# A change to a kernel

A Trainium2 kernel in raw Bass. Each change is traced through the code before it is run; then its result is given, and at the end why.

## The inputs

From the reference program:

~~~python
D_MODEL = 1024
BATCH = 1
SEQ = 1024
DEPTH = 1
CHUNK = 64
Q_BLOCK = 128
PLE_DIM = 256
D_FF = 4 * D_MODEL
EPS = 1e-6
GLA_HEADS = 4
GLA_DK = D_MODEL // 16
GLA_DV = D_MODEL // 8
GLA_GATE_RANK = 16
GLA_TAU = 16.0
GLA_WIDTH = GLA_HEADS * GLA_DV
MLA_HEADS = 8
MLA_NOPE = 64
MLA_ROPE = 32
MLA_V = 64
MLA_QK = MLA_NOPE + MLA_ROPE
MLA_Q_RANK = 256
MLA_KV_RANK = 128
MLA_WIDTH = MLA_HEADS * MLA_V
ROPE_THETA = 10000.0
D_MIX = GLA_WIDTH + MLA_WIDTH
IN_SPLITS = (GLA_HEADS * GLA_DK, GLA_HEADS * GLA_DK, GLA_WIDTH, GLA_GATE_RANK,
             GLA_WIDTH, MLA_Q_RANK, MLA_KV_RANK, MLA_ROPE)
D_IN = (GLA_HEADS * GLA_DK * 2 + GLA_WIDTH * 2 + GLA_GATE_RANK
        + MLA_Q_RANK + MLA_KV_RANK + MLA_ROPE)
CTX_LEN = 256
GRID_W = 64
N_MIXERS = 3
N_ATTN = (DEPTH + 2) // N_MIXERS
N_FNET = (DEPTH + 1) // N_MIXERS
N_RWKV = DEPTH // N_MIXERS
NORM_EPS = 1e-6
DA_HEADS = 8
DA_HEAD_DIM = D_MODEL // DA_HEADS // 2
ROPE_BASE = 10000.0
SUBLN_EPS = 1e-5
FN_GROUPS = 8
def setup_inputs(seed=0):
    out = dict(first_inputs(seed))
    for name, value in second_inputs(seed + 1).items():
        if name != "x":
            out[name + "_2"] = value
    return out
def setup_inputs(seed=0):
    import zlib
    import numpy as np
    out = dict(_drawn_inputs(seed))
    spreads = {}
    factors = {'gla_gate_b': 3.049,
     'mla_q_norm': 7.237,
     'mla_kv_norm': 3.843,
     'qk_norm_q': 6.832,
     'qk_norm_k': 6.745,
     'ple_norm': 4.795,
     'b_ple_gate': 4.874,
     'ctx_2': 8.0,
     'c_ctx_2': 7.507,
     'norm_gain_2': 8.0,
     'ada_b_2': 8.0,
     'final_gain_2': 7.722,
     'da_lam_q_2': 8.0,
     'da_lam_k_2': 8.0,
     'da_subln_gain_2': 22.15}
    for name, (base, spread) in spreads.items():
        noise = np.random.default_rng([zlib.crc32(name.encode()), seed]).standard_normal(out[name].shape)
        drawn = base * np.exp(spread * noise) if base else spread * noise
        out[name] = jnp.asarray(drawn.astype(out[name].dtype))
    for name, factor in factors.items():
        out[name] = (out[name] * factor).astype(out[name].dtype)
    return out
~~~

## The kernel

This version passes the check below. Parts that the changes do not touch are left out, as marked.

~~~python
from contextlib import ExitStack
import concourse.bass as bass
from concourse import mybir
F32 = mybir.dt.float32
F32R = mybir.dt.float32r
I32 = mybir.dt.int32
ALU = mybir.AluOpType
ACT = mybir.ActivationFunctionType
AX = mybir.AxisListType
P = 128
S = 1024
D = 1024
TT = S // P
KT = D // P
# ... lines 15 to 19 left out
GH, GDK, GDV, GR = 4, 64, 128, 16
MH, MNOPE, MROPE, MV, MQK = 8, 64, 32, 64, 96
MQR, MKVR = 256, 128
DH, DD = 8, 64
# ... lines 24 to 27 left out
class Tiles:
    def __init__(self):
        self.halves = [None, None]
    def __getitem__(self, at):
        rows, k, cols = at
        half, i = divmod(k, KT // 2)
        return self.halves[half][rows, i, cols]
class Chip:
# ... lines 36 to 46 left out
    def banks(self, name, ctx, n=8):
# ... lines 48 to 52 left out
    def renew_semaphores(self):
        nc, used = self.nc, self.used
        with nc.Block() as block:
            @block.gpsimd
            def _(pool):
                numbers = sorted(s.num for s in used)
                at = 0
                for i in range(1, len(numbers) + 1):
                    if i == len(numbers) or numbers[i] != numbers[i - 1] + 1:
                        nc.gpsimd.sem_clear(range(numbers[at], numbers[i - 1] + 1))
                        at = i
# ... lines 64 to 69 left out
    c.sums = c.sb("sums", [P, TT])
# ... lines 71 to 92 left out
    per = TT // HALVES
    return [([(c.H[:, t, :], load[t * P:(t + 1) * P, :] if load is not None else None)
              for t in range(h * per, (h + 1) * per)], gain, bias, (c.Xhi, c.Xlo), h * NCOL) for h in range(HALVES)]
def norm_transpose(nc, chip, name, parts):
    c = chip
    tiles = [x for part in parts for x in part[0]]
# ... lines 99 to 101 left out
    with ExitStack() as ctx:
# ... lines 103 to 108 left out
        banks = c.banks(f"{name}_ps", ctx)
# ... lines 110 to 118 left out
        def bank_of(n):
            h, k = divmod(n, KT)
            tile_list, gain, bias, out, at = parts[h]
            width = len(tile_list) * P
            return banks[n % 8][:, 0:width], k, slice(at, at + width), gain, bias, out
# ... lines 124 to 143 left out
        def _(pool):
            for h in range(len(parts)):
                cols = slice(first[h], first[h + 1])
# ... lines 147 to 194 left out
class Weights:
# ... lines 196 to 211 left out
    def load_chunk(self, sp, n):
# ... lines 213 to 215 left out
        at = 0
        for piece in (ap if isinstance(ap, list) else [ap]):
            w = piece.shape[1]
            sp.dma_start(self.stage[:, n % SLOTS, at:at + w], piece).then_inc(self.loaded[n % SLOTS], 16)
            at += w
# ... lines 221 to 265 left out
        banks = c.banks(f"{name}_ps", ctx)
# ... lines 267 to 323 left out
def latent_prepare(nc, chip, a, d):
# ... lines 325 to 328 left out
    with ExitStack() as ctx:
# ... lines 330 to 357 left out
        banks = c.banks("mp_ps", ctx)
# ... lines 359 to 375 left out
        def _(sp):
# ... lines 377 to 379 left out
            sp.dma_start(gq[:], a["qk_norm_q"].to_broadcast([P, MQK])).then_inc(loaded, 16)
            sp.dma_start(gk[:], a["qk_norm_k"].to_broadcast([P, MQK])).then_inc(loaded, 16)
            sp.dma_start(pos_i[:], a["positions"][0].rearrange("(t p) -> p t", p=P)).then_inc(loaded, 16)
            sp.dma_start(freq[:], a["inv_freq"].to_broadcast([P, 16])).then_inc(loaded, 16)
            for n, rows in enumerate(w_rows):
                sp.dma_start(w_f[:, n, 0:rows.shape[1]], rows).then_inc(wloaded[n], 16)
            for t in range(TT):
# ... lines 387 to 389 left out
                for q in range(2):
                    sp.wait_ge(lo_ready, 4 * t + 2 * (q + 1))
                    cols = slice(t * P, (t + 1) * P)
# ... lines 393 to 399 left out
        def _(pool):
# ... lines 401 to 406 left out
            for n, rows in enumerate(w_rows):
                w = rows.shape[1]
# ... lines 409 to 421 left out
        def _(act):
# ... lines 423 to 431 left out
            for n, rows in enumerate(w_rows):
                act.wait_ge(wloaded[n], 16)
                nc.scalar.activation(w_dst[n][0], w_f[:, n, 0:rows.shape[1]], ACT.Copy).then_inc(w_hi_ready, 1)
# ... lines 435 to 479 left out
        def _(dve):
# ... lines 481 to 488 left out
            step(nc.vector.tensor_tensor(ang[:], pos[:].unsqueeze(2).to_broadcast([P, TT, 16]),
                                         freq[:].unsqueeze(1).to_broadcast([P, TT, 16]), ALU.mult))
# ... lines 491 to 542 left out
            def norm_rope(t):
# ... lines 544 to 547 left out
                for g in range(2):
                    hs = slice(4 * g, 4 * g + 4)
                    nc.vector.tensor_tensor(nrm[:, b, 0, hs], bank[g][:, 0:QW].rearrange("p (h n) -> p h n", h=4),
                                            rs[:, 0, hs].unsqueeze(2).to_broadcast([P, 4, MQK]), ALU.mult)\
                        .then_inc(dve_step, 1)
                    nc.vector.tensor_tensor(nrm[:, b, 1, hs, 0:MNOPE],
                                            bank[2 + g][:].rearrange("p (h n) -> p h n", h=4)[:, :, 0:MNOPE],
                                            rs[:, 1, hs].unsqueeze(2).to_broadcast([P, 4, MNOPE]), ALU.mult)\
                        .then_inc(dve_step, 1)
                steps[0] += 4
                step(nc.vector.tensor_tensor(nrm[:, b, 1, :, MNOPE:],
                                             zc[:, t, 400:432].unsqueeze(1).to_broadcast([P, MH, MROPE]),
                                             rs[:, 1].unsqueeze(2).to_broadcast([P, MH, MROPE]), ALU.mult))
                for q, g in ((0, gq), (1, gk)):
                    x = nrm[:, b, q]
                    step(nc.vector.tensor_tensor(x, x, g[:].unsqueeze(1).to_broadcast([P, MH, MQK]), ALU.mult))
                    x1, x2 = x[:, :, 64:80], x[:, :, 80:96]
                    cs = cos[:, t].unsqueeze(1).to_broadcast([P, MH, 16])
                    sn = sin[:, t].unsqueeze(1).to_broadcast([P, MH, 16])
# ... lines 567 to 589 left out
        def _(pe):
# ... lines 591 to 599 left out
            def up(t):
                tok = slice(t * P, (t + 1) * P)
# ... lines 602 to 629 left out
def gated_linear_attention(nc, chip, a, d):
# ... lines 631 to 633 left out
    UNITS = [(h, p) for h in range(TT // CH) for p in range(GH // 2)]
# ... lines 635 to 638 left out
    BLOCKS = ([(0, 0, P, 0, P)] + [(1, at, 64, 0, 64) for at in range(0, P, 64)] +
              [(NQ - 1, at, 32, 0, 32) for at in range(0, P, 32)] + [(2, at, 16, 16, 16) for at in range(0, P, 32)])
    with ExitStack() as ctx:
# ... lines 642 to 651 left out
        causal = sb("causal", [P, P])
# ... lines 653 to 661 left out
        st = sb("st", [P, 4, P])
# ... lines 663 to 665 left out
        on = sb("on", [P, 2, CH, 2 * GDV])
        banks = c.banks("gla_ps", ctx)
# ... lines 668 to 684 left out
        scored, st_ready, st_used = sem("scored"), sem("st_ready"), sem("st_used")
# ... lines 686 to 692 left out
        def _(sp):
            first, second = slice(0, UT), slice(UT, S)
            for place, src, s in (
# ... lines 696 to 699 left out
                (causal[:], a["gla_causal"], mask_loaded),
                (v, d["gv"].rearrange("t p n -> p t n"), v_loaded),
                (gain[:], a["gla_out_norm"].to_broadcast([P, GDV]), gate_loaded),
# ... lines 703 to 712 left out
            for m in range(PIECES):
                g, half = divmod(m, 2)
                cols = slice(g * NCOL, (g + 1) * NCOL)
# ... lines 716 to 719 left out
                if half == 0:
                    if g >= 2:
                        store_row(g - 2)
                    sp.dma_start(ada_b[:, g % 2], a["ada_b_2"][:, cols].to_broadcast([2, NCOL]))\
# ... lines 724 to 729 left out
        def _(pool):
# ... lines 731 to 738 left out
            def prep(u, part):
# ... lines 740 to 742 left out
                if u >= 2 and part == 1:
                    pool.wait_ge(st_used, 2 * CH * (u - 1))
# ... lines 745 to 757 left out
            for n in range(CHUNKS):
                u, i = divmod(n, CH)
                if n < TT:
                    g = gate[:, n].rearrange("p (h n) -> p h n", h=GH)
                    nc.gpsimd.tensor_tensor(g, g, gain[:].unsqueeze(1).to_broadcast([P, GH, GDV]), ALU.mult)\
# ... lines 763 to 767 left out
        def _(act):
# ... lines 769 to 817 left out
                nc.scalar.activation(kdt[:, n % 2], banks[5][:, 0:P], ACT.Copy).then_inc(kdt_ready, 1)
            def square(n):
                act.wait_ge(st_used, 2 * (n + 1))
                if n:
                    act.wait_ge(o_summed, n)
                nc.scalar.activation(o_sq[:], banks[3 + n % 2][:, 0:2 * GDV], ACT.Square).then_inc(o_squared, 1)
            def out(u):
                h, p = UNITS[u]
                for i in range(2):
                    act.wait_ge(turned, 2 * u + i + 1)
                    nc.scalar.activation(c.Xhi[:, 2 * p + i, h * UT:(h + 1) * UT], banks[0][:], ACT.Copy)\
                        .then_inc(hi_ready, 1)
            for i in range(CH):
                prep(0, i)
            act.wait_ge(cond_loaded, 32)
            nc.scalar.activation(cond[:], cond_in[:], ACT.Silu).then_inc(cond_ready, 1)
            keys(0)
            for n in range(CHUNKS):
                u, i = divmod(n, CH)
                if u + 1 < len(UNITS):
                    prep(u + 1, i)
                if n + 1 < CHUNKS:
                    keys(n + 1)
                square(n)
                if i == 1 and u:
                    out(u - 1)
            out(len(UNITS) - 1)
        @block.vector
        def _(dve):
            steps = [0]
            def step(ins):
                steps[0] += 1
                ins.then_inc(dve_step, 1)
                dve.wait_ge(dve_step, steps[0])
            dve.wait_ge(loaded, 16 * 3)
            dve.wait_ge(ready0, 2)
            def difference(slot, block_len, ref, sign=1):
                bb = b[:].rearrange("p (n t) -> p n t", t=block_len)
                rr = bb[:, :, ref:ref + 1].to_broadcast([P, UT // block_len, block_len])
                o = diff[:, slot].rearrange("p (n t) -> p n t", t=block_len)
                return nc.vector.tensor_tensor(o, bb, rr, ALU.subtract) if sign > 0 else \
                    nc.vector.tensor_tensor(o, rr, bb, ALU.subtract)
            def prep(u, part):
                h, p = UNITS[u]
                qq = qT[:, p, h * UT:(h + 1) * UT]
                par = u % 2
                dve.wait_ge(qk_loaded[h], 32)
                def decayed(i, need, src):
                    dve.wait_ge(exp_ready, 7 * u + need)
                    nc.vector.tensor_tensor(qs[:, par, i], qq, src, ALU.mult).then_inc(q_used, 1)
                if part == 0:
                    dve.wait_ge(mag_ready, u + 1)
                    nc.vector.tensor_scalar(low[:], banks[0][:], gb[:, p:p + 1], 0.0, ALU.add, ALU.min)\
                        .then_inc(low_ready, 1)
                    dve.wait_ge(low_ready, u + 1)
                    dve.wait_ge(ln_ready, u + 1)
                    step(nc.vector.tensor_tensor(low[:], low[:], mag[:], ALU.subtract))
                    if u:
                        dve.wait_ge(exp_ready, 7 * u)
                    nc.vector.tensor_tensor_scan(b[:], reset[:], low[:], 0.0, ALU.mult, ALU.add).then_inc(b_ready, 1)
                    dve.wait_ge(b_ready, u + 1)
                    if u >= 2:
                        dve.wait_ge(st_used, 2 * CH * (u - 1))
                    difference(0, 2 * LEVELS[0], LEVELS[0] - 1).then_inc(diff_ready, 1)
                    difference(1, 2 * LEVELS[1], LEVELS[1] - 1).then_inc(diff_ready, 1)
                if part == 1:
                    decayed(0, 1, expo[:, 0])
                    difference(0, 2 * LEVELS[2], LEVELS[2] - 1).then_inc(diff_ready, 1)
                    decayed(1, 2, expo[:, 1])
                    step(difference(1, 16, 7))
                    nc.vector.tensor_scalar(diff[:, 1], diff[:, 1], 80.0 * TAU, -80.0 * TAU, ALU.min, ALU.max)\
                        .then_inc(diff_ready, 1)
                if part == 2:
                    decayed(2, 3, expo[:, 0])
                    difference(0, P, P - 1, -1).then_inc(diff_ready, 1)
                if part == 3:
                    decayed(3, 4, expo[:, 1])
                    dve.wait_ge(exp_ready, 7 * u + 6)
                    nc.vector.tensor_copy(dec[:, par], expo[:, 0].rearrange("p (c t) -> p c t", t=P)[:, :, P - 1])\
                        .then_inc(dve_step, 1)
                    steps[0] += 1
                    decayed(4, 6, expo[:, 0])
            def mask(n):
                for hd in range(2):
                    m = 2 * n + hd
                    dve.wait_ge(scored, m + 1)
                    if m >= 4:
                        dve.wait_ge(st_used, m - 3)
                    nc.vector.tensor_tensor(st[:, m % 4], banks[1 + m % 2][:, 0:P], causal[:], ALU.mult)\
                        .then_inc(st_ready, 1)
            def advance(n):
                u, i = divmod(n, CH)
                h, p = UNITS[u]
                dve.wait_ge(update_ready, n + 1)
                dve.wait_ge(st_used, 2 * (n + 1))
                for hd in range(2):
                    rows, cols = slice(64 * hd, 64 * hd + 64), slice(GDV * hd, GDV * (hd + 1))
                    last = nc.vector.scalar_tensor_tensor(
                        out=state[rows, p, cols], in0=state[rows, p, cols], scalar=dec[rows, u % 2, i:i + 1],
                        in1=banks[6][rows, cols], op0=ALU.mult, op1=ALU.add)
                last.then_inc(state_ready, 1)
                dve.wait_ge(o_squared, n + 1)
                if n:
                    dve.wait_ge(o_rstd, n)
                nc.vector.tensor_reduce(out=o_ss[:], in_=o_sq[:].rearrange("p (h n) -> p h n", h=2), op=ALU.add,
                                        axis=AX.X).then_inc(o_summed, 1)
            def finish(n):
                u, i = divmod(n, CH)
                h, p = UNITS[u]
                t = h * CH + i
                dve.wait_ge(gate_ready, t + 1)
                dve.wait_ge(o_rstd, n + 1)
                if i == 0 and u >= 2:
                    dve.wait_ge(turned, 2 * (u - 1))
                for hd in range(2):
                    cols = slice(GDV * hd, GDV * (hd + 1))
                    last = nc.vector.scalar_tensor_tensor(
                        out=on[:, u % 2, i, cols], in0=banks[3 + n % 2][:, cols], scalar=o_rs[:, n % 2, hd:hd + 1],
                        in1=gate[:, t, (2 * p + hd) * GDV:(2 * p + hd + 1) * GDV], op0=ALU.mult, op1=ALU.mult)
                last.then_inc(o_done, 1)
            def out(u):
                h, p = UNITS[u]
                for i in range(2):
                    dve.wait_ge(hi_ready, 2 * u + i + 1)
                    nc.vector.tensor_tensor(c.Xlo[:, 2 * p + i, h * UT:(h + 1) * UT], banks[0][:],
                                            c.Xhi[:, 2 * p + i, h * UT:(h + 1) * UT].bitcast(F32), ALU.subtract)\
                        .then_inc(lo_ready, 1)
            def row(g):
                dve.wait_ge(ada_w_used, 2 * (g + 1))
                dve.wait_ge(ada_b_loaded[g % 2], 16 * (g // 2 + 1))
                if g >= 2:
                    dve.wait_ge(ada_stored[g % 2], 16 * (g // 2))
                nc.vector.tensor_tensor(ada_row[:, g % 2], banks[7][0:2, :], ada_b[:, g % 2], ALU.add)\
                    .then_inc(ada_row_ready, 1)
            for i in range(CH):
                prep(0, i)
            dve.wait_ge(mask_loaded, 16)
            mask(0)
            for n in range(CHUNKS):
                u, i = divmod(n, CH)
                if n % 2 == 0 and 0 < n <= PIECES:
                    row(n // 2 - 1)
                if u + 1 < len(UNITS):
                    prep(u + 1, i)
                if n + 1 < CHUNKS:
                    mask(n + 1)
                if n:
                    finish(n - 1)
                advance(n)
                if i == 1 and u:
                    out(u - 1)
            finish(CHUNKS - 1)
            out(len(UNITS) - 1)
        @block.tensor
        def _(pe):
            pe.wait_ge(loaded, 16 * 3)
            for t in range(TT):
                last = nc.tensor.transpose(banks[t // 4][0:GR, (t % 4) * P:(t % 4 + 1) * P], glow[:, t, :], c.ident[:])
            last.then_inc(gl_turned, 1)
            pe.wait_ge(gl_ready, 2)
            pe.wait_ge(ready0, 2)
            def gates(u):
                h, p = UNITS[u]
                if u:
                    pe.wait_ge(low_ready, u)
                if u >= 3:
                    pe.wait_ge(lo_ready, 2 * (u - 2))
                nc.tensor.matmul(banks[0][:], w2[:, p * P:(p + 1) * P], glowT[:, h * UT:(h + 1) * UT],
                                 start=True, stop=True).then_inc(pre_ready, 1)
            def scores(n):
                u, i = divmod(n, CH)
                par = u % 2
                tok = slice(i * P, (i + 1) * P)
                if i == 0:
                    pe.wait_ge(q_used, 5 * (u + 1))
                    pe.wait_ge(k_used, 5 * (u + 1))
# ... lines 994 to 1010 stand in the diff
                t, par = h * CH + i, u % 2
                tok = slice(i * P, (i + 1) * P)
                vv = v[:, t, 2 * p * GDV:(2 * p + 2) * GDV]
                pe.wait_ge(kdt_ready, n + 1)
                if n:
                    pe.wait_ge(state_ready, n)
                nc.tensor.matmul(banks[6][:, 0:2 * GDV], kdt[:, n % 2], vv, start=True, stop=True)\
                    .then_inc(update_ready, 1)
                if n >= 2:
                    pe.wait_ge(o_done, n - 1)
                ob = banks[3 + n % 2]
                nc.tensor.matmul(ob[:, 0:2 * GDV], qs[:, par, NQ, tok], state[:, p], start=True, stop=True,
                                 skip_group_check=True)
                for hd in range(2):
                    m = 2 * n + hd
                    pe.wait_ge(st_ready, m + 1)
                    last = nc.tensor.matmul(ob[:, GDV * hd:GDV * (hd + 1)], st[:, m % 4],
                                            vv[:, GDV * hd:GDV * (hd + 1)], start=False, stop=True,
                                            skip_group_check=True)
                    last.then_inc(st_used, 1)
            def out(u):
                pe.wait_ge(o_done, (u + 1) * CH)
                ahead = min(u + 3, len(UNITS))
                pe.wait_ge(mag_ready, ahead)
                pe.wait_ge(low_ready, ahead)
                for hd in range(2):
                    if 2 * u + hd:
                        pe.wait_ge(lo_ready, 2 * u + hd)
                    for i in range(CH):
                        last = nc.tensor.transpose(banks[0][:, i * P:(i + 1) * P], on[:, u % 2, i, GDV * hd:GDV * (hd + 1)],
                                                   c.ident[:])
                    last.then_inc(turned, 1)
            def modulate(m):
                g, half = divmod(m, 2)
                if half == 0:
                    pe.wait_ge(cond_ready, 1)
                    if g:
                        pe.wait_ge(ada_row_ready, g)
                pe.wait_ge(ada_w_loaded[m % 4], 16 * (m // 4 + 1))
                for k in range(KT // 2):
                    last = nc.tensor.matmul(banks[7][0:2, :], cond[:, half * (KT // 2) + k, :], ada_w[:, m % 4, k],
                                            start=(half == 0 and k == 0), stop=(half == 1 and k == KT // 2 - 1))
                last.then_inc(ada_w_used, 1)
            gates(0)
            scores(0)
            pe.wait_ge(v_loaded, 16)
            for n in range(CHUNKS):
                u, i = divmod(n, CH)
                if i == 0 and u + 1 < len(UNITS):
                    gates(u + 1)
                if i == 3 or n + 1 == CHUNKS:
                    outputs(n)
                if n + 1 < CHUNKS:
                    scores(n + 1)
                if i != 3:
                    outputs(n)
                if n < PIECES:
                    modulate(n)
                if i == 1 and u:
                    out(u - 1)
            out(len(UNITS) - 1)
def latent_attention(nc, chip, a, d):
    c = chip
    HEADS_OUT = GH * GDV // P
    QT = S // P
    N = MH * QT
    first_chunk = []
    m = 0
    for n in range(N + 1):
        first_chunk.append(m)
        m += (n % QT) // 4 + 1
    with ExitStack() as ctx:
        sb = lambda n, s, dt=F32: c.sb("ma_" + n, s, dt, ctx=ctx)
        sem = lambda n: c.sem("ma_" + n, ctx)
        q_hi, q_lo = sb("q_hi", [MQK, 2, S], F32R), sb("q_lo", [MQK, 2, S], F32R)
        k_hi, k_lo = sb("k_hi", [MQK, 2, S], F32R), sb("k_lo", [MQK, 2, S], F32R)
        v = sb("v", [P, 2, TT, 2, MV], F32R)
        prob = sb("prob", [P, 3, S])
        diag = sb("diag", [P, 3, P])
        o_low = sb("o_low", [MV, NCOL])
        o_sum = sb("o_sum", [MV, NCOL])
        pT_hi, pT_lo = sb("pT_hi", [P, TT, NCOL], F32R), sb("pT_lo", [P, TT, NCOL], F32R)
        low_score, sums, inv = (sb(x, [P, 2]) for x in ("low_score", "sums", "inv"))
        mask_f = sb("mask_f", [1, 2, P])
        mask = sb("mask", [1, 2, P], F32R)
        scores = [ctx.enter_context(nc.psum_tensor(f"ma_scores{i}", [P, S], F32)) for i in range(2)]
        turn_bank = c.banks("ma_turn", ctx, 3)
        o_bank = c.banks("ma_o", ctx, 1)
        loaded = [sem(f"loaded{i}") for i in range(2)]
        mask_ready, scored, low_score_ready, exp_ready = (
            sem("mask_ready"), sem("scored"), sem("low_score_ready"), sem("exp_ready"))
        inv_ready, diag_ready, turned, hi_ready, lo_ready = (
            sem("inv_ready"), sem("diag_ready"), sem("turned"), sem("hi_ready"), sem("lo_ready"))
        x_loaded = sem("x_loaded")
        mod_scale = sb("mod_scale", [P, 2, KT])
        mod_loaded, mod_ready = sem("mod_loaded"), sem("mod_ready")
        o_ready, o_low_ready, o_sum_ready, o_hi, o_lo = (
            sem(x) for x in ("o_ready", "o_low_ready", "o_sum_ready", "o_hi", "o_lo"))
        block = ctx.enter_context(nc.Block())
        @block.sync
        def _(sp):
# ... lines 1112 to 1121 left out
            for i in range(2):
                for place, at in ((c.mod_bias[:, i], 0), (mod_scale[:, i], D)):
                    sp.dma_start(place, d["mod_row"][i, at:at + D].rearrange("(k p) -> p k", p=P)).then_inc(mod_loaded, 16)
# ... lines 1125 to 1132 left out
        def _(pe):
            pe.wait_ge(mask_ready, 4)
            def score(n):
# ... lines 1136 to 1141 left out
                q = slice(qt * P, (qt + 1) * P)
                keys = (qt + 1) * P
                for at in range(0, keys, NCOL):
                    end = min(at + NCOL, keys)
                    out = scores[n % 2][:, at:end]
                    nc.tensor.matmul(out, q_hi[:, s, q], k_hi[:, s, at:end], start=True, stop=False)
                    nc.tensor.matmul(out, q_hi[:, s, q], k_lo[:, s, at:end], start=False, stop=False)
                    last = nc.tensor.matmul(out, q_lo[:, s, q], k_hi[:, s, at:end], start=False, stop=True)
                last = nc.tensor.matmul(scores[n % 2][:, keys - P:keys], mask[:, 0], mask[:, 1], start=False,
                                        stop=True, skip_group_check=True)
                last.then_inc(scored, 1)
# ... lines 1153 to 1163 left out
            def values(m):
# ... lines 1165 to 1169 left out
                for j in range(n_k):
                    at = max(0, j - 4 * half) * P
                    both = v[:, h % 2, j].rearrange("p a v -> p (a v)")
                    nc.tensor.matmul(o_bank[0][:, at:], both, pT_hi[:, j, at:], start=(j == 0), stop=True,
                                     skip_group_check=True)
                    last = nc.tensor.matmul(o_bank[0][0:MV, at:], v[:, h % 2, j, 0], pT_lo[:, j, at:],
# ... lines 1176 to 1190 left out
        def _(act):
# ... lines 1192 to 1201 left out
            def high(n):
                qt = n % QT
                q = slice((qt % 4) * P, (qt % 4 + 1) * P)
# ... lines 1205 to 1211 left out
            def out(m):
# ... lines 1213 to 1218 left out
                rows = slice(64 * (h % 2), 64 * (h % 2) + 64)
                nc.scalar.activation(c.Xhi[rows, HEADS_OUT + h // 2, half * NCOL:(half + 1) * NCOL], o_sum[:],
# ... lines 1221 to 1231 left out
        def _(dve):
            def row_min(n):
                keys = (n % QT + 1) * P
                i = slice(n % 2, n % 2 + 1)
                dve.wait_ge(scored, n + 1)
                nc.vector.tensor_reduce(out=low_score[:, i], in_=scores[n % 2][:, 0:keys], op=ALU.min, axis=AX.X)\
                    .then_inc(low_score_ready, 1)
            def invert(n):
                i = slice(n % 2, n % 2 + 1)
# ... lines 1241 to 1244 left out
            def low(n):
                qt = n % QT
                q = slice((qt % 4) * P, (qt % 4 + 1) * P)
# ... lines 1248 to 1254 left out
            def out(m):
# ... lines 1256 to 1261 left out
                rows = slice(64 * (h % 2), 64 * (h % 2) + 64)
                cols = slice(half * NCOL, (half + 1) * NCOL)
                nc.vector.tensor_tensor(c.Xlo[rows, HEADS_OUT + h // 2, cols], o_sum[:],
                                        c.Xhi[rows, HEADS_OUT + h // 2, cols].bitcast(F32), ALU.subtract)\
# ... lines 1266 to 1284 left out
def project_into_residual(nc, chip, name, weights, gate=None):
    c = chip
    groups = [[weights[k * P:(k + 1) * P, n * NCOL:(n + 1) * NCOL] for k in range(KT)] for n in range(HALVES)]
    with ExitStack() as ctx:
# ... lines 1289 to 1297 left out
        banks = c.banks(f"{name}_ps", ctx)
# ... lines 1299 to 1319 left out
        def _(pe):
            for n, (g, t) in enumerate(outs):
                if n >= 8:
                    pe.wait_ge(added, n - 7)
                tok = slice(t * P, (t + 1) * P)
# ... lines 1325 to 1329 left out
        def _(dve):
            if gate is not None:
                dve.wait_ge(gate_loaded, 16)
            for n, (g, t) in enumerate(outs):
                cols = slice(g * NCOL, (g + 1) * NCOL)
# ... lines 1335 to 1341 left out
def mlp(nc, chip, a):
# ... lines 1343 to 1345 left out
    with ExitStack() as ctx:
# ... lines 1347 to 1361 left out
        def rows(n):
# ... lines 1363 to 1367 left out
            at = g * NCOL + j * P
            return a["w_mlp_down"][0, at:at + P, half * NCOL:(half + 1) * NCOL]
        @block.sync
        def _(sp):
            for n in range(G * 2 * KT):
                if n >= SLOTS:
                    sp.wait_ge(w_lo_ready, n - SLOTS + 1)
                sp.dma_start(stage[:, n % SLOTS], rows(n)).then_inc(loaded[n % SLOTS], 16)
# ... lines 1376 to 1418 left out
        def _(dve):
            for g in range(G):
# ... lines 1421 to 1430 left out
                for o in range(DOWN):
                    n = g * DOWN + o
                    t, half = divmod(o, HALVES)
                    cols = slice(half * NCOL, (half + 1) * NCOL)
# ... lines 1435 to 1438 left out
        def _(pe):
            for g in range(G):
# ... lines 1441 to 1450 left out
                for o in range(DOWN):
                    n = g * DOWN + o
                    t, half = divmod(o, HALVES)
                    tok = slice(t * P, (t + 1) * P)
# ... lines 1455 to 1466 left out
def ple(nc, chip, a):
# ... lines 1468 to 1471 left out
    for half in range(HALVES):
        cols = slice(half * NCOL, (half + 1) * NCOL)
        groups.append([proj[k * P:(k + 1) * P, cols] for k in range(PK)])
        groups.append([gate_w[k * P:(k + 1) * P, cols] for k in range(KT)])
    with ExitStack() as ctx:
# ... lines 1477 to 1484 left out
        banks = c.banks("ple_ps", ctx)
# ... lines 1486 to 1492 left out
        def _(sp):
            for h in range(2):
# ... lines 1495 to 1498 left out
                if h == 0:
                    sp.dma_start(bias[:], a["b_ple_gate"].to_broadcast([P, D])).then_inc(bias_loaded, 16)
# ... lines 1501 to 1505 left out
        def _(pe):
# ... lines 1507 to 1514 left out
            for half in range(HALVES):
                for t in range(TT):
                    n = half * TT + t
                    tok = slice(t * P, (t + 1) * P)
# ... lines 1519 to 1550 left out
        def _(dve):
# ... lines 1552 to 1558 left out
            for n in range(2 * TT):
                half, t = divmod(n, TT)
                cols = slice(half * NCOL, (half + 1) * NCOL)
# ... lines 1562 to 1570 left out
def differential_project(nc, chip, a, d, ctx_hi, ctx_lo):
# ... lines 1572 to 1576 left out
    tiles = {g: TT + CT if g in K_G + V_G else TT for g in range(G)}
# ... lines 1578 to 1583 left out
    with ExitStack() as ctx:
# ... lines 1585 to 1592 left out
        banks = c.banks("dp_ps", ctx, BANKS)
# ... lines 1594 to 1642 left out
        def places(n):
            g, o = outs[n]
            hs = slice(4 * (g % 2), 4 * (g % 2) + 4)
# ... lines 1646 to 1694 left out
        def _(dve):
# ... lines 1696 to 1716 left out
            for n, (g, o) in enumerate(outs):
                if n < R:
# ... lines 1719 to 1722 left out
                    if o < TT:
                        x = banks[n % BANKS][:].rearrange("p (m a b q) -> p m a b q", a=2, b=2, q=16)
                        y = dst.rearrange("p m (a b q) -> p m a b q", a=2, b=2, q=16)
                        cs, sn = (t[:, o].rearrange("p (a q) -> p a q", a=2).unsqueeze(1).to_broadcast([P, 8, 2, 16])
# ... lines 1727 to 1748 left out
def differential_attention(nc, chip, a, d):
# ... lines 1750 to 1756 left out
    PIECES = [(at, min(at + NCOL, K)) for at in range(0, K, NCOL)]
    with ExitStack() as ctx:
# ... lines 1759 to 1765 left out
        low_score, sums, inv = (sb(x, [P, 2, 2]) for x in ("low_score", "sums", "inv"))
# ... lines 1767 to 1775 left out
        scored, low_score_ready, exp_ready = sem("scored"), sem("low_score_ready"), sem("exp_ready")
# ... lines 1777 to 1783 left out
        def _(sp):
            sp.dma_start(lam_in[:, 0], a["da_lam_q_2"].to_broadcast([P, 2, DD])).then_inc(lam_loaded, 16)
            sp.dma_start(lam_in[:, 1], a["da_lam_k_2"].to_broadcast([P, 2, DD])).then_inc(lam_loaded, 16)
# ... lines 1787 to 1806 left out
        def _(pe):
            def score(n, z):
# ... lines 1809 to 1814 left out
                for at, end in PIECES:
                    for i, k in enumerate((k_hi, k_lo)):
                        last = nc.tensor.matmul(scores[z][:, at:end], q[:, s, z, qt * P:(qt + 1) * P],
                                                k[:, s, z, at:end], start=(i == 0), stop=(i == 1))
                last.then_inc(scored, 1)
# ... lines 1820 to 1856 left out
        def _(act):
# ... lines 1858 to 1866 left out
            def high(n, i):
                qs = slice((n % 4) * P, (n % 4 + 1) * P)
# ... lines 1869 to 1893 left out
        def _(pool):
            for n in range(N + 1):
                if n < N:
# ... lines 1897 to 1899 left out
                    nc.gpsimd.tensor_tensor(p1, p1, ratio[:, i].to_broadcast([P, K - SHARE]), ALU.mult)\
# ... lines 1901 to 1912 left out
        def _(dve):
# ... lines 1914 to 1922 left out
            def row_min(n, z):
                dve.wait_ge(scored, 2 * n + z + 1)
# ... lines 1925 to 1940 left out
            def low(n, i):
                qs = slice((n % 4) * P, (n % 4 + 1) * P)
# ... lines 1943 to 1963 left out
def head_norm_project(nc, chip, a, d):
# ... lines 1965 to 1974 left out
    with ExitStack() as ctx:
# ... lines 1976 to 1983 left out
        rows = sb("rows", [DH, DH, P])
# ... lines 1985 to 1987 left out
        banks = c.banks("hp_ps", ctx, BANKS)
# ... lines 1989 to 1999 left out
        def _(sp):
# ... lines 2001 to 2018 left out
            sp.dma_start(gate[:], d["mod_row"][0:1, 2 * D:3 * D].to_broadcast([P, D])).then_inc(gate_loaded, 16)
# ... lines 2020 to 2089 left out
        def _(pe):
# ... lines 2091 to 2097 left out
            def wide(n):
# ... lines 2099 to 2102 left out
                nc.tensor.matmul(wide_bank[n % 2][:], rows[:, h, :], rs[:], start=True, stop=True)\
                    .then_inc(wide_ready, 1)
            def result(n):
# ... lines 2106 to 2110 left out
                tok = slice(t * P, (t + 1) * P)
# ... lines 2112 to 2131 left out
        def _(dve):
            dve.wait_ge(gain_loaded, 16)
            nc.vector.tensor_scalar(gain[:], gain[:], 1.0 - LAMBDA_INIT, None, ALU.mult).then_inc(gain_ready, 1)
            nc.vector.tensor_copy(rows[:], c.ident[0:DH, 0:DH].unsqueeze(2).to_broadcast([DH, DH, P]))\
# ... lines 2136 to 2142 left out
            def low(n):
                half, h = divmod(n, DH)
                cols = slice(half * NCOL, (half + 1) * NCOL)
# ... lines 2146 to 2148 left out
            def add(n):
                half, g, t = outs[n]
                cols = slice(g * NCOL, (g + 1) * NCOL)
# ... lines 2152 to 2174 left out
def final_norm(nc, chip, a, out):
    c = chip
    with ExitStack() as ctx:
# ... lines 2178 to 2183 left out
        def _(pool):
            for h in range(2):
                cols = slice(4 * h, 4 * h + 4)
# ... lines 2187 to 2197 left out
        def _(sp):
            sp.dma_start(gain[:], a["final_gain_2"].rearrange("(a n) -> a n", a=1).to_broadcast([P, D]))\
# ... lines 2200 to 2204 left out
def program(nc, a, out):
    with ExitStack() as ctx:
# ... lines 2207 to 2222 left out
        with ExitStack() as x_ctx:
# ... lines 2224 to 2226 left out
            rows = [slice(k * P, (k + 1) * P) for k in range(KT)]
# ... lines 2228 to 2231 left out
            tok_place = lambda name, width: (lambda o: [(d[name][o], slice(0, width))])
            groups = [
                ([[w_in[r, g_low:g_r], w_in[r, c_q:c_q + MQR + MKVR + MROPE]] for r in rows], False,
                 tok_place("zc", 432), ACT.Copy, one),
                ([w_in[r, 0:NCOL] for r in rows], True,
                 lambda o: [(d["gqk"][o // HALVES, :, (o % HALVES) * NCOL:(o % HALVES + 1) * NCOL], slice(0, NCOL))],
                 ACT.Copy, lambda o: GDK ** -0.5 if o < TT // 2 else 1.0),
                ([w_in[r, NCOL:2 * NCOL] for r in rows], False, tok_place("gv", NCOL), ACT.Copy, one),
                ([w_in[r, g_r:c_q] for r in rows], False, tok_place("gr", NCOL), ACT.Silu, one),
# ... lines 2241 to 2291 left out
    for name, array in [(n, inputs[n]) for n in _INS] + list(shape_constants().items()):
        array = np.ascontiguousarray(array)
# ... lines 2294 to 2300 left out
~~~

## The check

Each version is built for the chip and then run in the instruction-level simulator with its race detector on. The run must end, and the outputs must be finite and agree with the reference within bounds. A version can fail by a data race, a semaphore race, a deadlock, NaN or inf, wrong values, a read of memory that it has not written, or a refusal by the build. The simulator fills memory that was never written with NaN and refuses most reads of bytes that still belong to an earlier tile.

## Change 1, to the kernel above

~~~diff
--- before.py
+++ after.py
@@ -994,17 +994,17 @@
                 if n:
                     pe.wait_ge(kdt_ready, n)
                 nc.tensor.transpose(banks[5][:, 0:P], ks[:, par, NQ, tok], c.ident[:]).then_inc(kd_turned, 1)
-                for hd in range(2):
-                    m = 2 * n + hd
-                    rows = slice(64 * hd, 64 * hd + 64)
-                    if m >= 2:
-                        pe.wait_ge(st_ready, m - 1)
-                    for lv, at, n_s, ahead, n_t in BLOCKS:
-                        at_s, at_t = i * P + at, i * P + at + ahead
-                        last = nc.tensor.matmul(banks[1 + m % 2][at:at + n_s, at + ahead:at + ahead + n_t],
+                if n:
+                    pe.wait_ge(st_ready, 2 * n)
+                for lv, at, n_s, ahead, n_t in BLOCKS:
+                    at_s, at_t = i * P + at, i * P + at + ahead
+                    for hd in range(2):
+                        rows = slice(64 * hd, 64 * hd + 64)
+                        last = nc.tensor.matmul(banks[1 + hd][at:at + n_s, at + ahead:at + ahead + n_t],
                                                 ks[rows, par, lv, at_s:at_s + n_s], qs[rows, par, lv, at_t:at_t + n_t],
                                                 start=True, stop=True, skip_group_check=True)
-                    last.then_inc(scored, 1)
+                        if (lv, at, n_s, ahead, n_t) == BLOCKS[-1]:
+                            last.then_inc(scored, 1)
             def outputs(n):
                 u, i = divmod(n, CH)
                 h, p = UNITS[u]
~~~

### Trace

1. The diff has one hunk, inside `scores(n)` on the tensor queue.
 - Removed: the outer `for hd`, with `if m >= 2: pe.wait_ge(st_ready, m - 1)` in each trip, and `last.then_inc(scored, 1)` after each head's blocks.
 - Added: `if n: pe.wait_ge(st_ready, 2 * n)` once, before all blocks.
 - Swapped loops: blocks outside, heads inside. The output bank is `banks[1 + hd]` instead of `banks[1 + m % 2]`.
 - Added: an increment of `scored` under a tuple test against `BLOCKS[-1]`.
 - Touched: PSUM banks 1 and 2, `ks` and `qs` as operands, semaphores `st_ready` and `scored`. There is no new buffer.

2. Bank index. With m = 2n + hd, m % 2 equals hd for every n. For n = 0 the banks are 1 and 2; for n = 5, m is 10 and 11 and the banks are again 1 and 2. The reader `mask(n)` still uses `banks[1 + m % 2][:, 0:P]`, so writer and reader agree.

3. Operand slices. `rows` is 0:64 for hd = 0 and 64:128 for hd = 1, as the removed lines had it. `at_s` and `at_t` depend only on i and the block, so hoisting them above the head loop changes no value. `par`, `lv`, `n_s` and `n_t` are unchanged, as is each output slice `[at:at + n_s, at + ahead:at + ahead + n_t]`. The output starts are partitions 0, 32, 64 or 96, which are legal column tiles; operand starts are 0 or 64, legal row tiles.

4. Does the increment fire exactly once per head? `BLOCKS` holds 1 + 2 + 4 + 4 = 11 tuples. The last is (2, 96, 16, 16, 16). The first group has n_s = 128, the second 64, the third 32; the fourth group has `at` 0, 32, 64, 96. Only the final tuple has both n_s = 16 and at = 96, whatever NQ is. The test is true once for hd = 0 and once for hd = 1, so each call adds 2 to `scored`. After call n the count is 2n + 2, as before. `last` is the matmul just issued in that trip, so the increment sits on the right instruction.

5. Does `scored` = 2n + 1 still mean that bank 1 is complete? The order is now block 0 hd 0, block 0 hd 1, up to block 10 hd 0 (increment), block 10 hd 1 (increment). All 11 writes to bank 1 precede the first increment in program order. The Trainium skill's TensorE page states that MATMULs start and end in program order even when packed in different row groups; only LDWEIGHTS is pulled ahead. The first increment therefore follows every hd 0 write, and the second every hd 1 write. `mask` waits `scored >= m + 1`, which is 2n + 1 for bank 1 and 2n + 2 for bank 2. Both still fit, and no increment of the second head can stand in for the first.

6. Bank collision between TensorE and the Vector engine. After `scored` = 2n + 1, `mask` may read bank 1 while block 10 of hd 1 writes bank 2. These are different banks. In the other direction, call n must not overwrite a bank that `mask(n - 1)` still reads. The old waits were `st_ready >= 2n - 1` for bank 1 and `>= 2n` for bank 2. `mask(n - 1)` raises `st_ready` to 2n - 1 after reading bank 1 and to 2n after reading bank 2. The new wait for 2n comes before any block and covers both. For n = 1 it is 2, with both reads of `mask(0)` finished. For n = 0 there is no earlier reader in this pair of banks from this loop, and the old code also waited for nothing at m = 0 and 1.

7. Collision between row tiles. Heads 0 and 1 use rows 0:64 and 64:128, so adjacent matmuls now alternate row tiles and can overlap in the array. The Trainium skill's PSUM page warns that different row tiles may not write one bank at the same time. Here each row tile owns its bank: rows 0:64 always write bank 1, rows 64:128 always bank 2. The next call keeps the same pairing. The neighbours are the transpose into `banks[5]` before the blocks, `outputs` into banks 6 and 3 or 4, and `gates(1)` into `banks[0]` right after `scores(0)`, so none shares a bank with the blocks. The suspicion closes on `banks[1 + hd]`.

8. Accumulation bits and overwriting. Every block matmul is `start=True, stop=True`, so it overwrites and depends on no earlier partial sum. Clearing bits in bank 1 does not touch bank 2. Within one bank the refinement order matters: the 128 by 128 block first, then 64, 32, 16. For bank 1 the sequence is still blocks 0 to 10 in list order, likewise for bank 2. Block 0 writes all 128 partitions and 128 columns, so every byte that `mask` reads is written. The final values are unchanged.

9. Could the earlier, stronger wait close a cycle? In PE iteration n with i not 3, the order is `scores(n + 1)`, then `outputs(n)`. `scores(n + 1)` now needs `st_ready >= 2n + 2` before its first block, hence both heads of `mask(n)`.
 - `mask(n)` with hd = 1, m = 2n + 1, needs `scored >= 2n + 2`, from `scores(n)`, already issued, and `st_used >= 2n - 2`, from `outputs(n - 2)`, issued earlier.
 - The vector queue issues `mask(n)` in its iteration n - 1, after `advance(n - 2)`, which needs `st_used >= 2n - 2`, again `outputs(n - 2)`. Neither needs `outputs(n)` or anything behind the new wait.

10. First trips. `scores(0)` runs with no wait on `st_ready`; `mask(0)` raises it to 1, 2. PE iteration 0 calls `scores(1)`, which waits for 2, met by `mask(0)`. Then `outputs(0)` waits for 1 and 2.
 A middle trip, n = 3 (i = 3): `outputs(3)` runs first, waiting for `st_ready` 7 and 8 from `mask(3)`; then `scores(4)` waits for 8, already met.
 Last trip, n + 1 = CHUNKS: only `outputs` is called; `scores(CHUNKS - 1)` was issued one trip earlier and waited for 2(CHUNKS - 1), which `mask(CHUNKS - 2)` reaches.

11. The old code already reached the same value, 2n, before its hd = 1 blocks. The change only moves that wait ahead of the hd = 0 blocks and issues nothing between that `mask(n - 1)` could depend on: its bank 2 read needs `scores(n - 1)` and not the hd = 0 blocks of call n. So no cycle arises there either.

12. Other waits in the function. The printed `q_used`, `k_used` and `kdt_ready` waits stand above the hunk and are kept. `qs` and `ks` rows of both heads come from the same prep for the pair, and those counts are demanded at i == 0 before any block, so reading hd = 1 rows earlier needs no extra wait. The reuse of `qs`, `ks` and `diff` on other engines is gated by `st_used`, raised in `outputs`, later on the same queue than the blocks of the same chunk.

13. Weighing. No fault was found. The riskiest new access is the interleaving of two row tiles under one shared wait; it closes on `banks[1 + hd]`, which keeps each row tile in its own bank, and on `pe.wait_ge(st_ready, 2 * n)`, which covers both earlier readers. The forecast is that the check passes.

Verdict before the run: it passes the check (chance of passing: 95 in 100).

### Result

The version passed the check.

## Why change 1 passed

A near version failed with a data race:

~~~text
PsumBankConflict: PSUM bank conflict (core 0): PE WRITE(gla_ps1) and the earlier PE WRITE(gla_ps1) both use PSUM bank 1, partitions 0-31, and nothing orders them: the earlier instruction is PE instruction #1139 and engine PE is only synchronized with PE instructions through #1137. PSUM collision: two Tensor Engine matmuls from different row tiles (stationary operands at SBUF partitions 0 and 64, tiling mode 64x128) write the same PSUM bank quadrant (partitions 0-127 and 0-127) without ordering. The PE array runs different row tiles of one tiling mode concurrently; on trn2 this is NRT error 1004 (PSUM_COLLISION) at 4 or more fp32 columns per matmul and silently wrong sums at 1-2 columns.
[cut]
~~~

From that version to this one (the hunks that bear on the fault; one other is left out):

~~~diff
--- before.py
+++ after.py
@@ -899,10 +899,11 @@
                     decayed(4, 6, expo[:, 0])
             def mask(n):
-                dve.wait_ge(scored, n + 1)
-                if n >= 2:
-                    dve.wait_ge(st_used, 2 * (n - 1))
-                at = 2 * (n % 2)
-                nc.vector.tensor_tensor(st[:, at:at + 2], banks[1 + n % 2][:, 0:2 * P].rearrange("p (a b) -> p a b", b=P),
-                                        causal[:].unsqueeze(1).to_broadcast([P, 2, P]), ALU.mult).then_inc(st_ready, 1)
+                for hd in range(2):
+                    m = 2 * n + hd
+                    dve.wait_ge(scored, m + 1)
+                    if m >= 4:
+                        dve.wait_ge(st_used, m - 3)
+                    nc.vector.tensor_tensor(st[:, m % 4], banks[1 + m % 2][:, 0:P], causal[:], ALU.mult)\
+                        .then_inc(st_ready, 1)
             def advance(n):
                 u, i = divmod(n, CH)
@@ -994,14 +995,15 @@
                     pe.wait_ge(kdt_ready, n)
                 nc.tensor.transpose(banks[5][:, 0:P], ks[:, par, NQ, tok], c.ident[:]).then_inc(kd_turned, 1)
-                if n >= 2:
-                    pe.wait_ge(st_ready, n - 1)
-                for hd in range(2):
-                    rows = slice(64 * hd, 64 * hd + 64)
-                    for lv, at, n_s, ahead, n_t in BLOCKS:
-                        at_s, at_t = i * P + at, i * P + at + ahead
-                        last = nc.tensor.matmul(banks[1 + n % 2][at:at + n_s, hd * P + at + ahead:hd * P + at + ahead + n_t],
+                if n:
+                    pe.wait_ge(st_ready, 2 * n)
+                for lv, at, n_s, ahead, n_t in BLOCKS:
+                    at_s, at_t = i * P + at, i * P + at + ahead
+                    for hd in range(2):
+                        rows = slice(64 * hd, 64 * hd + 64)
+                        last = nc.tensor.matmul(banks[1 + hd][at:at + n_s, at + ahead:at + ahead + n_t],
                                                 ks[rows, par, lv, at_s:at_s + n_s], qs[rows, par, lv, at_t:at_t + n_t],
                                                 start=True, stop=True, skip_group_check=True)
-                last.then_inc(scored, 1)
+                        if (lv, at, n_s, ahead, n_t) == BLOCKS[-1]:
+                            last.then_inc(scored, 1)
             def outputs(n):
                 u, i = divmod(n, CH)
~~~

The change interleaves the two heads, whose operands start at partitions 0 and 64 (`rows = slice(64 * hd, 64 * hd + 64)`), so neighbouring matmuls sit in different row tiles. The PSUM skill page says different row tiles may not access one bank at the same time and that software must prevent it. What keeps this right is the output `banks[1 + hd]`: row tile 0 writes only bank list entry 1, row tile 64 only entry 2, in every call.

The near version wrote both heads into `banks[1 + n % 2]`, at column offset `hd * P`. Its message names `gla_ps1`, two PE writes, "stationary operands at SBUF partitions 0 and 64, tiling mode 64x128", partitions 0-127 on both sides: very likely the full-height first block of each head. Disjoint columns did not help, since the rule goes by bank and quadrant.

Reuse across calls is closed by `pe.wait_ge(st_ready, 2 * n)`: `mask(n - 1)` raises `st_ready` to 2n only after reading both banks. Each head's count on `scored` follows its own eleventh block, and matmuls complete in program order by the TensorE page, so `scored >= m + 1` in `mask` means that bank is complete.

On a chip. No chip run of this version is shown, and a pass in the simulator leaves that open.

The trace in hindsight. Step 7 decided it: each row tile owns its bank, the very thing the near version lacked. The counts hold on recount: 11 blocks per head, `scored` 2n + 2 after call n, `st_ready` 2n after `mask(n - 1)`. One false step is 12: "kept" is said of the printed `q_used`, `k_used` and `kdt_ready` waits standing above the hunk, which is right for the first two (the `kdt_ready` wait is a kept context line inside the hunk), but "The reuse of `qs`, `ks` and `diff` on other engines is gated by `st_used`" is too wide: within a unit `difference(0, ...)` in part 1 rewrites `diff` with no `st_used` wait of its own, only after the `exp_ready` wait in `decayed`. The change leaves that alone. Two lists are also short, though their conclusions stand: step 7 omits `modulate(n)`, which can follow `scores(n + 1)` where i is 3 and writes `banks[7]`, and step 9 omits `row` and `prep`, which the vector queue issues before `mask(n)` in that iteration. Step 12's claim about `ks` rests partly on left-out lines. The pass settles, for the checker, the row-tile doubt and the cycle doubt of step 9.

To carry over. When a change interleaves matmuls of one tiling mode whose operands start at different row-tile partitions, check that each row tile writes its own PSUM bank or quadrant, or that a wait or an explicit drain orders the writes; without that, separate columns of one bank and quadrant are not enough.
